# A change to a kernel

A Trainium2 kernel in raw Bass. Each change is traced through the code before it is run; then its result is given, and at the end why.

## The inputs

From the reference program:

~~~python
D_MODEL = 1024
BATCH = 1
SEQ = 512
DEPTH = 2
D_FF = 2816
D_MIX = D_MODEL
HEAD_DIM = 64
N_HEADS = 8
N_KV_HEADS = 2
GROUP = N_HEADS // N_KV_HEADS
ATTN_W = N_HEADS * HEAD_DIM
KV_W = N_KV_HEADS * HEAD_DIM
CONV_CH = D_MIX - ATTN_W
CONV_WIDTH = 31
WINDOW = 128
BLOCK = 128
ROT_DIM = HEAD_DIM // 4
ROPE_THETA = 500000.0
PLE_DIM = 256
EPS = 1e-6
IN_W = ATTN_W + 2 * KV_W + 2 * CONV_CH
SPLITS = (ATTN_W, ATTN_W + KV_W, ATTN_W + 2 * KV_W, ATTN_W + 2 * KV_W + CONV_CH)
N_GDN = 6
N_NSA = 6
N_NSA_KV = 2
NSA_REP = N_NSA // N_NSA_KV
N_SB = 4
D_GDN = N_GDN * HEAD_DIM
D_NSA = N_NSA * HEAD_DIM
D_NSA_KV = N_NSA_KV * HEAD_DIM
D_SB = N_SB * HEAD_DIM
D_MIX_2 = D_GDN + D_NSA + D_SB
GDN_CONV = 4
GDN_CHUNK = 64
CMP_LEN = 32
CMP_STRIDE = 16
CMP_HIDDEN = 128
SEL_BLOCK = 64
SEL_TOPK = 16
WINDOW_2 = 512
Q_BLOCK = 128
FFN_CONV = 3
D_PLE = 256
ROPE_THETA_2 = 10000.0
NEG = -1e30
FORCE_SCORE = 1e4
SPLIT_POINTS = tuple(int(c) for c in np.cumsum(SPLIT_SIZES)[:-1])
def setup_inputs(seed=0):
    out = dict(first_inputs(seed))
    for name, value in second_inputs(seed + 1).items():
        if name != "x":
            out[name + "_2"] = value
    return out
def setup_inputs(seed=0):
    import zlib
    import numpy as np
    out = dict(_drawn_inputs(seed))
    spreads = {}
    factors = {'ffn1_norm': 4.172,
     'attn_out_norm': 2.839,
     'conv_out_norm': 3.582,
     'ffn2_norm': 6.932,
     'ple_norm': 5.36,
     'ln_mix_2': 4.817,
     'gdn_norm_2': 24.156,
     'nsa_pe_k_2': 8.0,
     'nsa_norm_2': 64.0,
     'sb_norm_2': 64.0,
     'ln_ffn_2': 7.29,
     'ln_ple_2': 64.0,
     'ple_norm_2': 180.542,
     'ln_final_2': 167.247,
     'nsa_pe_v_2': 7.651}
    for name, (base, spread) in spreads.items():
        noise = np.random.default_rng([zlib.crc32(name.encode()), seed]).standard_normal(out[name].shape)
        drawn = base * np.exp(spread * noise) if base else spread * noise
        out[name] = jnp.asarray(drawn.astype(out[name].dtype))
    for name, factor in factors.items():
        out[name] = (out[name] * factor).astype(out[name].dtype)
    return out
~~~

## The kernel

This version passes the check below. Parts that the changes do not touch are left out, as marked.

~~~python
import itertools
from contextlib import ExitStack, contextmanager
import numpy as np
import concourse.bass as bass
from concourse import mybir
F32 = mybir.dt.float32
F32R = mybir.dt.float32r
I32 = mybir.dt.int32
ACT = mybir.ActivationFunctionType
ALU = mybir.AluOpType
AX_X = mybir.AxisListType.X
P = 128
T = 512
# ... lines 14 to 25 left out
FFN_UNITS = sum(2 * g + DC for g in GROUPS)
# ... lines 27 to 65 left out
class Layout:
    def __init__(self, nc, start, size):
        self.nc, self.at, self.end = nc, start, start + size
    def __call__(self, name, shape, dt=F32):
        size = 4 * int(np.prod(shape[1:]))
        t = self.nc.alloc_sbuf_tensor_at(name, shape, dt, offset=self.at)
        self.at += (size + 31) // 32 * 32
        assert self.at <= self.end, (name, self.at, self.end)
        return t
CONST = {}
CON_A = 2 * P + 1
def const_columns():
    q = np.arange(P)
    parts = {}
    parts["ident"] = np.eye(P)
    parts["eps"] = np.full((P, 1), EPS)
    parts["mean_d"] = np.full((P, P), 1.0 / D)
    parts["eps2"] = np.full((P, 1), EPS * EPS)
    parts["mean_eps"] = np.full((P, P), EPS / D)
    parts["mean_c"] = np.full((P, P), 1.0 / 512)
    causal = np.where(q[None, :] <= q[:, None], 0.0, NEG)
    parts["band"] = np.concatenate([np.where(q[None, :] > q[:, None], 0.0, NEG), causal], 1)
    r = q % HD
    partner = np.where(r < 8, q + 8, np.where(r < 16, q - 8, q))
    parts["swap1"] = (q[:, None] == partner[None, :]) * 1.0
    f = np.float32(500000.0) ** (-np.arange(0, 16, 2, dtype=np.float32) / np.float32(16))
    parts["freq1"] = np.where(r < 16, f[r % 8], 0.0)[:, None]
    parts["sign1"] = np.where(r < 8, -1.0, np.where(r < 16, 1.0, 0.0))[:, None]
    r2 = q % HD
    parts["swap2"] = (q[:, None] == np.where(r2 < 32, q + 32, q - 32)[None, :]) * 1.0
    f2 = np.float32(10000.0) ** (-np.arange(32, dtype=np.float32) / np.float32(32))
    parts["freq2"] = f2[r2 % 32][:, None]
    parts["sign2"] = np.where(r2 < 32, -1.0, 1.0)[:, None]
    parts["head_sum"] = (q[:, None] // HD == q[None, :] // HD) * 1.0
    parts["causal"] = np.concatenate([np.zeros((P, 3 * P)), causal], 1)
    parts["seen"] = np.where(q[:, None] <= q[None, :], 0.0, NEG)
    parts["before"] = np.where(q[:, None] < q[None, :], 0.0, NEG)
    parts["neg_tri"] = np.where(q[:, None] >= q[None, :], -1.0, 0.0)
    parts["neg_one"] = np.full((P, P), -1.0)
    parts["pick"] = np.concatenate([np.repeat((q % 32 == h)[:, None] * 1.0, P, 1) for h in range(6)], 1)
    parts["pick2"] = np.concatenate([(q[:, None] % 32 == 2 * t + q[None, :] // HD) * 1.0 for t in range(3)], 1)
    for n in range(LEVELS + 1):
        s = 2 ** n
        parts[f"level{n}"] = ((q[:, None] // (2 * s) == q[None, :] // (2 * s)) & (q[:, None] // s % 2 == 0)
                              & (q[None, :] // s % 2 == 1)) * 1.0
    tok = q[:, None] + P * np.arange(NB)[None, :]
    parts["cmp_mask"] = np.where(16 * np.arange(32)[None, None, :] + 31 <= tok[:, :, None], 0.0, NEG).reshape(P, -1)
    parts["cmp_any"] = (tok >= 31) * 1.0
    at, cols = {}, 0
    for k, v in parts.items():
        at[k] = (cols, v.shape[1])
        cols += v.shape[1]
    return at, np.concatenate(list(parts.values()), 1).astype(np.float32)
# ... lines 119 to 127 left out
for _k, _w in [("mix", 8), ("ffn", 8), ("gate", 8), ("ple", 8), ("conv", 36), ("fconv", 132), ("a_log", 1), ("dt", 1),
# ... lines 129 to 133 left out
def build(nc, io, which):
    with ExitStack() as ctx:
# ... lines 136 to 138 left out
        sb = Layout(nc, base, room - 256)
        at, table = const_columns()
        NCONST = table.shape[1]
        h = sb("h", [P, DC, T])
        x_at = sb.at
        xh = sb("xh", [P, DC, T], F32R)
        xl = sb("xl", [P, DC, T], F32R)
        f_at = sb.at
        fh = sb("fh", [P, 8, T], F32R)
        fl = sb("fl", [P, 8, T], F32R)
# ... lines 149 to 154 stand in the diff
        rstd = sb("rstd", [P, T])
        gbuf_at = sb.at
        gbuf = sb("gbuf", [P, T])
        ubuf = sb("ubuf", [P, T])
        sbuf = sb("sbuf", [P, T])
        fbuf = sb("fbuf", [P, T])
        sq = sb("sq", [P, 2, T])
        e_at = sb.at
        e_t = sb("e_t", [P, DC, T])
        gfin = sb("gfin", [P, 24])
        mix_at = sb.at
        small1 = Layout(nc, mix_at, sb.end - mix_at)("small1", [P, NS1])
        small2 = Layout(nc, mix_at, sb.end - mix_at)("small2", [P, NS2])
        acc1 = Layout(nc, f_at, 4096)("acc1", [P, T])
        acc2 = Layout(nc, f_at + 2048, 2048)("acc2", [P, T])
        def c(name):
            a, n = at[name]
            return con[:, a:a + n]
        ps = [ctx.enter_context(nc.psum_tensor(f"ps{k}", [P, 512], F32)) for k in range(8)]
        DB, STAT, BK = ps[0:2], ps[2], ps[3:8]
# ... lines 175 to 180 left out
        def start_block(first, sems):
            with ExitStack() as own:
                s = {n: own.enter_context(nc.semaphore(n)) for n in ["start_in", "start_dve", "start_act"]}
                ids = [v.num for v in s.values()]
                tb = Layout(nc, f_at, 32768)
# ... lines 186 to 189 left out
                with nc.Block() as block:
                    @block.sync
                    def _(sp):
                        n = 2
                        sp.dma_start(posi[:, :], io["pos" + k]).then_inc(s["start_in"], 16)
                        sp.dma_start(con[:, :], io["consts"]).then_inc(s["start_in"], 16)
# ... lines 196 to 253 left out
        def final_norm(gain, out):
            with ExitStack() as own:
                s = {n: own.enter_context(nc.semaphore(n)) for n in ["gain_in", "fin_sq", "fin_sum", "fin_dve", "fin_out"]}
                ids = [v.num for v in s.values()]
                gcol = Layout(nc, f_at, 32768)("gcol" + gain, [P, DC])
# ... lines 259 to 297 left out
        COMMON = ["x_hi", "x_lo",
                  "sq_done", "sq_add", "sq_sum", "stat_read", "act_step", "dve_step", "silu", "ff", "ff_hi", "ff_lo",
# ... lines 300 to 315 left out
        def act_split(act, s, st, i, k):
# ... lines 317 to 319 left out
            nc.scalar.activation(wh[k % 2][:, :], raw[k % 4][:, :], ACT.Copy).then_inc(s["w_hi"], 1)
        def dve_split(dve, s, st, i, k):
            dve.wait_ge(s["w_hi"], i * 4 + (k + 1))
            nc.vector.tensor_tensor(wl[k % 2][:, :], raw[k % 4][:, :], wh[k % 2][:, :].bitcast(F32),
                                    ALU.subtract).then_inc(s["w_lo"], 1)
# ... lines 325 to 355 left out
        def act_tile(act, s, st, j, gain, n, dst=xh):
            scale = 1.0 if isinstance(gain, str) else gain[:, j:j + 1]
            nc.scalar.activation(dst[:, j, :], h[:, j, :], ACT.Copy, scale=scale).then_inc(s["x_hi"], 1)
# ... lines 359 to 383 left out
        def dve_tile(dve, s, st, j, gain, n, hi=xh, lo=xl):
            dve.wait_ge(s["x_hi"], n + 1)
            scale = 1.0 if isinstance(gain, str) else gain[:, j:j + 1]
            nc.vector.scalar_tensor_tensor(lo[:, j, :], h[:, j, :], scale,
                                           hi[:, j, :].bitcast(F32), ALU.mult, ALU.subtract).then_inc(s["x_lo"], 1)
# ... lines 389 to 514 left out
        def act_swiglu(act, s, st, i, k, chunk, n, g8, size):
# ... lines 516 to 520 left out
            nc.scalar.activation(fh[:, chunk, :], fbuf[:, :], ACT.Copy).then_inc(s["ff_hi"], 1)
# ... lines 522 to 524 left out
            v.tensor_tensor(gbuf[:, :], DB[k % 2][:, :], rstd[:, :], ALU.mult).then_inc(s["bank"], 1)
            dve_split(dve, s, st, i, k + 2)
            dve.wait_ge(s["unit"], i * 4 + (k + 2))
            v.tensor_tensor(ubuf[:, :], DB[(k + 1) % 2][:, :], rstd[:, :], ALU.mult).then_inc(s["bank"], 1)
# ... lines 529 to 535 left out
        def block1():
# ... lines 537 to 543 left out
            with ExitStack() as own:
# ... lines 545 to 593 left out
                for layer in range(DEPTH):
# ... lines 595 to 598 left out
                    with nc.Block() as block:
                        @block.sync
                        def _(sp):
                            if first:
                                sp.dma_start(raw[0][:, :], stream(0)[0]).then_inc(s["raw0"], 16)
                                for q in range(4):
                                    sp.dma_start(h[:, 2 * q:2 * q + 2, :], io["x"][:, 2 * q:2 * q + 2])\
                                        .then_inc(s[f"h_in{q}"], 16)
                                    if q == 0:
                                        sp.dma_start(con[:, 0:CON_A], io["consts"][:, 0:CON_A]).then_inc(s["con_a"], 16)
                                for u in range(1, 4):
                                    sp.dma_start(raw[u][:, :], stream(0)[u]).then_inc(s[f"raw{u}"], 16)
                                sp.dma_start(con[:, CON_A:], io["consts"][:, CON_A:]).then_inc(s["con_in"], 16)
# ... lines 612 to 652 left out
                        def _(pe):
                            st = Count()
                            mm = nc.tensor.matmul
# ... lines 656 to 717 left out
                            def values(m):
                                b = m // 4
                                keys = 1 if b == 0 else 2
                                pe.wait_ge(s["pt_ready"], m + 1)
                                if m % 4 == 0 and b >= 2:
                                    pe.wait_ge(s["o_ready"], b - 1)
                                for e in range(2):
                                    hd = m % 4 * 2 + e
                                    for kb in range(keys):
                                        last = mm((BK[3], DB[0])[b % 2][:, hd * HD:(hd + 1) * HD],
                                                  pt[:, m % 2, e, kb * P:(kb + 1) * P],
                                                  v_tok[:, b - keys + 1 + kb, hd // 4 * HD:hd // 4 * HD + HD],
                                                  start=(kb == 0), stop=(kb == keys - 1))
                                last.then_inc(s["pv_mm"], 1)
# ... lines 732 to 780 left out
                            mm(STAT[:, :], c("mean_d"), e_sum, start=True, stop=True).then_inc(s["e_mm"], 1)
# ... lines 782 to 816 left out
                        def _(act):
                            st = Count(w_hi=o + (not first))
                            A = nc.scalar.activation
                            if first:
                                act.dma_start(small[:, :], io["small1"][layer]).then_inc(s["small_in"], 16)
# ... lines 822 to 831 left out
                            act.dma_start(p_t[:, :, :], io["p1"][layer]).then_inc(s["p_in"], 16)
                            done = built = 0
                            for n in range(14):
                                if n < 13:
                                    act_split(act, s, st, 0, o + U1_IN + n + 2)
                                if n < 8 and n % 2 == 0:
                                    act.wait_ge(s["bank"], o + U1_IN + n + 1)
                                    A(sbuf[:, :], v_t[:, :], ACT.Sigmoid).then_inc(s["gate"], 1)
# ... lines 840 to 846 left out
                            A(p_hi[:, :, :], p_t[:, :, :], ACT.Copy).then_inc(s["p_hi"], 1)
# ... lines 848 to 903 left out
                            for q in range(CT):
                                act.wait_ge(s["conv_normed"], q + 1)
                                A(fh[:, 4 + q, :], y[:, q, :], ACT.Copy).then_inc(s["conv_hi"], 1)
# ... lines 907 to 944 left out
                            for n in range(DC):
# ... lines 946 to 948 left out
                                A(sbuf[:, :], DB[n % 2][:, :], ACT.Sigmoid).then_inc(s["sig"], 1)
# ... lines 950 to 960 left out
                        def _(dve):
# ... lines 962 to 976 left out
                                v.tensor_tensor(fbuf[:, :], buf[:, :], cos[:, :], ALU.mult).then_inc(s["dve_step"], 1)
# ... lines 978 to 999 left out
                            for n in range(14):
# ... lines 1001 to 1017 left out
                                if n < 8 and n % 2 == 1:
                                    dve.wait_ge(s["gate"], n // 2 + 1)
# ... lines 1020 to 1064 left out
                            def finish(b):
                                cols = slice(b * H1, (b + 1) * H1)
# ... lines 1067 to 1081 left out
                            def attn_lo(b):
                                dve.wait_ge(s["attn_hi"], b + 1)
                                cols = slice(b * P, (b + 1) * P)
                                v.tensor_tensor(fl[:, 0:4, cols],
                                                TAIL[b][:, :].rearrange("p (c t) -> p c t", c=4),
                                                fh[:, 0:4, cols].bitcast(F32), ALU.subtract).then_inc(s["attn_lo"], 1)
                            scale(0)
                            for m in range(PAIRS):
# ... lines 1090 to 1097 left out
                                if m == 1:
                                    dve.wait_ge(s["p_hi"], 1)
                                    v.tensor_tensor(p_lo[:, :, :], p_t[:, :, :], p_hi[:, :, :].bitcast(F32),
                                                    ALU.subtract).then_inc(s["p_lo"], 1)
# ... lines 1102 to 1113 left out
                                if m == 7:
                                    dve.wait_ge(s["mean_mm"], 1)
                                    for q in range(CT):
                                        v.tensor_tensor(y[:, q, :], y[:, q, :], STAT[:, :], ALU.subtract)\
# ... lines 1118 to 1138 left out
                            for q in range(CT):
                                dve.wait_ge(s["conv_hi"], q + 1)
                                v.tensor_tensor(fl[:, 4 + q, :], y[:, q, :], fh[:, 4 + q, :].bitcast(F32),
                                                ALU.subtract).then_inc(s["conv_lo"], 1)
# ... lines 1143 to 1178 left out
                                v.tensor_tensor(gbuf[:, :], sbuf[:, :], e_t[:, n, :], ALU.mult).then_inc(s["bank"], 1)
# ... lines 1180 to 1188 left out
                    nc.gpsimd.sem_clear(range(min(ids), max(ids) + 1))
                    nc.all_engine_barrier()
        def block2():
# ... lines 1192 to 1198 stand in the diff
                              "z_mm", "z_abs", "z_ln", "z_sp", "e_mm", "e_exp", "sbo_mm", "sb_done",
                              "w1_in", "dup_in", "dup_ready",
                              "hid_zero", "hid_mm", "hid", "cmp_mm", "cmp_kv", "cs_mm", "cs_sub",
# ... lines 1202 to 1205 left out
            with ExitStack() as own:
                s = {n: own.enter_context(nc.semaphore(n)) for n in names}
                ids = [v.num for v in s.values()]
                s.update(flow)
                m = Layout(nc, mix_at, sb.end - mix_at)
                small = small2
                m.at += -(-4 * NS2 // 32) * 32
                gl_ = Layout(nc, m.at, 32768)
                gh, gl = (gl_(f"gate2{n}", [P, DC, T], F32R) for n in ("hi", "lo"))
                small_end = m.at
# ... lines 1216 to 1218 left out
                tok_at = m.at
                tok = m("tok", [P, 4, NB, P])
                rows_t = m("rows_t", [P, T])
                rows_k = m("rows_k", [P, NB, P])
                o_all = Layout(nc, e_at, 16384)("o_all", [P, NB, D])
                cbuf = m("cbuf", [P, 2, T + 3])
                ybuf = m("ybuf", [P, T])
                f = Layout(nc, f_at, 32768)
# ... lines 1227 to 1232 stand in the diff
                    return small[:, o:o + n]
                gtaps = g("conv").rearrange("p (c j) -> p c j", c=9)
                ftaps = g("fconv").rearrange("p (c j) -> p c j", j=3)
# ... lines 1236 to 1241 left out
                def act_conv_pair(act, s, st, i, k, chunk, n, g8, size):
                    w = chunk * 2 + 2 * g8
                    def first_tap(half):
                        act.wait_ge(s["bank"], i * 4 + (k + half + 1))
                        nc.scalar.activation((ybuf, ubuf)[half][:, :], cbuf[:, half, 3:], ACT.Copy,
# ... lines 1247 to 1261 left out
                    nc.scalar.activation(fh[:, chunk, :], fbuf[:, :], ACT.Copy).then_inc(s["ff_hi"], 1)
                def dve_conv_pair(dve, s, st, i, k, chunk, n, g8, size):
                    v = nc.vector
                    w = chunk * 2 + 2 * g8
                    def remainder(chunk, n):
                        dve.wait_ge(s["ff_hi"], n + 1)
                        v.tensor_tensor(fl[:, chunk, :], fbuf[:, :], fh[:, chunk, :].bitcast(F32), ALU.subtract)\
# ... lines 1269 to 1297 left out
                a = Layout(nc, x_at, 32768)
                hd2 = lambda layout_, name: [layout_(f"{name}{n}", [P, NB, P]) for n in range(2)]
                a_at = a.at
# ... lines 1301 to 1303 left out
                p_l = Layout(nc, a_at, 8192)
                p_hi = p_l("p_hi2", [P, 2, T], F32R)
                p_lo = p_l("p_lo2", [P, 2, T], F32R)
                tri_t = [hd2(a, "tri_t"), hd2(Layout(nc, tok_at, 4096), "tri_u")]
                b2_ = Layout(nc, gbuf_at, 12288)
# ... lines 1309 to 1314 left out
                eg, egl, bet, beg = (tiny[:, n * 24:(n + 1) * 24].rearrange("p (b h) -> p b h", b=NB) for n in range(4))
                last = tiny[:, 96:108].rearrange("p (t b) -> p t b", t=3)
                hsum = tiny[:, 200:264].rearrange("p (b h) -> p b h", b=NB)
                gate_w = tiny[:, 128:200].rearrange("p (b c) -> p b c", b=NB)
                g6 = rows_t[0:6, :]
                ALL = slice(0, P)
                def by_head(ap):
                    return ap.rearrange("p b (h d) -> p b h d", d=HD)
                def col_bc(ap, shape):
                    return ap.unsqueeze(len(shape) - 1).to_broadcast(shape)
                def col_bc_mid(ap):
                    return ap.unsqueeze(2).to_broadcast([P, 2, HN, 32])
                soft, ones = cbuf[0:6, 0, 3:], cbuf[0:6, 1, 3:]
                def pe_rows(pe, s):
                    mm, tr = nc.tensor.matmul, nc.tensor.transpose
                    pe.wait_ge(s["g_rows"], 1)
                    for b in range(NB):
                        tr(BK[2][:, b * P:(b + 1) * P], rows_t[:, b * P:(b + 1) * P], c("ident"))
                    for t in range(GT):
                        ins = mm(BK[3][:, 4 * t:4 * t + 4], c("pick2")[0:6, t * P:(t + 1) * P], g6[:, P - 1::P],
                                 start=True, stop=True)
                    ins.then_inc(s["rows_mm"], 1)
# ... lines 1337 to 1345 stand in the diff
                    st.up("act_step")
# ... lines 1347 to 1352 stand in the diff
                    A(eg, rows_k[:, :, 0:6], ACT.Exp).then_inc(s["act_step"], 1)
                    st.up("act_step")
                    A(egl, rows_k[:, :, 96:102], ACT.Exp).then_inc(s["tok_exp"], 1)
                    A(last, BK[3][:, 0:12].rearrange("p (t b) -> p t b", t=3), ACT.Exp).then_inc(s["last_exp"], 1)
                def dve_soft(dve, s, st):
                    v = nc.vector
                    dve.wait_ge(s["bank"], o + 1)
                    v.tensor_scalar(soft, rows_t[0:6, :], g("dt")[0:6, :], None, ALU.add)\
# ... lines 1361 to 1364 left out
                def dve_rows(dve, s, st):
# ... lines 1366 to 1375 left out
                    for b in range(NB):
                        v.tensor_tensor_scan(g6[:, blk_of(b)], ones[:, blk_of(b)], soft[:, blk_of(b)],
# ... lines 1378 to 1380 left out
                    gb = g6.rearrange("p (b t) -> p b t", b=NB)
                    v.tensor_tensor(rows_t[96:102, :].rearrange("p (b t) -> p b t", b=NB),
                                    gb[:, :, P - 1:P].to_broadcast([6, NB, P]), gb, ALU.subtract)\
                        .then_inc(s["g_rows"], 1)
                def dve_row_toks(dve, s, st):
                    v = nc.vector
                    dve.wait_ge(s["rows_mm"], 1)
# ... lines 1388 to 1400 stand in the diff
                SQUARES = {1: 3, 2: 4, 4: 5, 8: 6, 10: 0, 15: 7, 16: 1}
                SQ_ORDER = (3, 4, 5, 6, 0, 7, 1, 2)
                cl = Layout(nc, f_at + 18432, 14336)
# ... lines 1404 to 1408 left out
                def blk_of(b):
                    return slice(b * P, (b + 1) * P)
# ... lines 1411 to 1418 left out
                def pre_reader(t, i):
                    if i < READS:
                        return "pre_read", READS * t + i + 1
# ... lines 1422 to 1427 stand in the diff
                    back = 4 if t == 0 else 1
                    if (t, i) == (1, 0):
                        pe.wait_ge(s["pre_read"], READS)
                    if i >= back or t:
# ... lines 1432 to 1441 stand in the diff
                        for b in range(NB):
                            ins = mm(bank[:, blk_of(b)], qkv[r, 3 + t, blk_of(b)],
                                     kb_t[r, blk_of(b)] if i % 2 else qkv[r, t, blk_of(b)], start=True, stop=True)
                    elif i < 9:
# ... lines 1446 to 1452 stand in the diff
                        for b in range(NB):
                            ins = tr(bank[:, blk_of(b)], tri_t[t % 2][hd][:, b, :], c("ident"))
                    ins.then_inc(s["pre_mm"], 1)
                def dve_pre(dve, s, st, t, i):
                    v = nc.vector
                    sh = [P, NB, 2, HD]
                    h2 = slice(2 * t, 2 * t + 2)
# ... lines 1460 to 1464 left out
                    elif i < 3:
                        for b in range(NB):
                            ins = v.scalar_tensor_tensor(dec[i - 1][:, b, :], bank[:, blk_of(b)],
                                                         rows_k[:, b, 2 * t + i - 1:2 * t + i], c("seen"),
                                                         ALU.subtract, ALU.add)
# ... lines 1470 to 1482 left out
                    elif i == 8:
                        v.tensor_tensor(heads4(qkv[:, 6 + t, :]), heads4(bank), col_bc(bet[:, :, h2], sh), ALU.mult)\
                            .then_inc(s["pre_read"], 1)
                def dve_tri0(dve, s, st, t):
                    for hd in range(2):
                        dve.wait_ge(s["low0"], 2 * t + hd + 1)
                        nc.vector.tensor_tensor(tri_t[t % 2][hd][:, :, :],
                                                c("ident").unsqueeze(1).to_broadcast([P, NB, P]), dec[hd][:, :, :],
                                                ALU.subtract).then_inc(s["tri0"], 1)
# ... lines 1492 to 1500 left out
                def act_tri0(act, s, st, t):
                    for hd in range(2):
                        act.wait_ge(s["pre_mm"], PIECES * t + 11 + hd)
                        nc.scalar.activation(tri[hd][:, :, :], view(pre_bank(t, 10 + hd)), ACT.Copy)\
# ... lines 1505 to 1528 left out
                def act_mid(act, s, st, t, lv):
                    for hd in range(2):
# ... lines 1531 to 1534 left out
                        nc.scalar.activation(mid[hd][:, :, :], view(DB[hd]), ACT.Copy).then_inc(s["u_ready"], 1)
                def act_turned(act, s, st, t, lv):
                    for hd in range(2):
                        act.wait_ge(s["tt_mm"], (t * (LEVELS - 1) + lv - 1) * 2 + hd + 1)
                        nc.scalar.activation(tri[hd][:, :, :], view(DB[hd]), ACT.Copy).then_inc(s["tri_ready"], 1)
                def dve_upper(dve, s, st, t, lv):
                    for hd in range(2):
                        dve.wait_ge(s["v_mm"], turn(t, lv, hd) + 1)
                        x = tri_t[t % 2][hd]
                        nc.vector.tensor_tensor(x[:, :, :], x[:, :, :], view(DB[hd]), ALU.subtract)\
# ... lines 1545 to 1559 left out
                def pe_uw(pe, s, t):
# ... lines 1561 to 1565 left out
                    for hd in range(2):
                        cols = slice(hd * HD, hd * HD + HD)
# ... lines 1568 to 1612 left out
                def pe_sb_logits(pe, s, hd):
                    mm = nc.tensor.matmul
# ... lines 1615 to 1670 left out
                def act_sb_late(act, s, st, phase):
                    hd, k = divmod(phase, 4)
                    if k == 0 and hd < HS:
                        act.wait_ge(s["z_abs"], 3 * hd + 3)
                        nc.scalar.activation(az[:, :], az[:, :], ACT.Exp, scale=-1.0).then_inc(s["act_step"], 1)
                        act.wait_ge(s["act_step"], st.up("act_step"))
# ... lines 1677 to 1747 left out
                def pe_cmp(pe, s):
                    mm = nc.tensor.matmul
# ... lines 1750 to 1777 left out
                def pe_cmp_out(pe, s, qb):
                    mm = nc.tensor.matmul
# ... lines 1780 to 1822 left out
                def act_dup(act, s):
                    act.wait_ge(s["post_done"], 1)
                    act.wait_ge(s["bank"], o + 3)
                    for k in range(2):
                        src = roped[:, 0, :] if k == 0 else vc_t[:, :]
                        for gr in range(2):
                            for half in range(2):
                                act.dma_start(dup[k][half * HD:half * HD + HD, gr, :],
                                              src[gr * HD:gr * HD + HD, :]).then_inc(s["dup_in"], 16)
                def act_hidden(act, s, st):
# ... lines 1833 to 1835 left out
                    A(hid[:, 0:2, 0:NCMP], BK[4][:, 0:62].rearrange("p (g n) -> p g n", g=2), ACT.Silu)\
                        .then_inc(s["act_step"], 1)
                    act.wait_ge(s["act_step"], st.up("act_step"))
# ... lines 1839 to 1846 left out
                def act_cmp_copy(act, s, st):
                    act.wait_ge(s["ct_mm"], 1)
                    nc.scalar.activation(et_a[:, :], BK[3][:, :], ACT.Copy).then_inc(s["ct_ready"], 1)
# ... lines 1850 to 1856 left out
                def dve_dup(dve, s, st, k):
                    dve.wait_ge(s["dup_in"], 128)
# ... lines 1859 to 1874 left out
                def dve_cmp(dve, s, st):
# ... lines 1876 to 1879 left out
                        v.tensor_copy(kc2[r, gr, 0:NCMP], STAT[r, 0:NCMP]).then_inc(s["dve_step"], 1)
                        st.up("dve_step")
                    for q in range(4):
                        r = slice(32 * q, 32 * q + 32)
                        v.tensor_copy(v_a[r, q, :], STAT[r, 64:128]).then_inc(s["dve_step"], 1)
                        st.up("dve_step")
                    v.tensor_copy(v_b2[0:32, 0, :], STAT[0:32, 64:128]).then_inc(s["dve_step"], 1)
                    st.up("dve_step")
                    v.tensor_copy(v_b2[32:64, 1, :], STAT[32:64, 64:128]).then_inc(s["cmp_kv"], 1)
                def dve_cmp_scores(dve, s, st):
                    v = nc.vector
                    for b in range(2):
# ... lines 1892 to 1898 left out
                        v.tensor_reduce(mx_c[:, 12 * b:12 * b + 12], flat, AX_X, ALU.max).then_inc(s["dve_step"], 1)
                        dve.wait_ge(s["dve_step"], st.up("dve_step"))
                        v.tensor_tensor(flat, flat, col_bc(mx_c[:, 12 * b:12 * b + 12], [P, 12, 32]), ALU.subtract)\
                            .then_inc(s["cs_sub"], 1)
                wc = wgt_c.rearrange("p (q r g) -> p q r g", q=NB, r=3)
                def dve_cmp_turn(dve, s, st):
# ... lines 1905 to 1911 left out
                    v.tensor_tensor(wc, wc, gate_w[:, :, 0:HN].rearrange("p q (g r) -> p q r g", g=2), ALU.mult)\
# ... lines 1913 to 1942 left out
                def dve_out(dve, s, st, m_):
# ... lines 1944 to 1949 left out
                    v.tensor_tensor(wgt[:, 0:HN], wgt[:, 0:HN], gate_w[:, qb, HN * (kind + 1):HN * (kind + 2)],
# ... lines 1951 to 1991 left out
                def act_hi(act, s, st, p_):
                    q = HEADS[p_]
                    if q < GT:
                        act.wait_ge(s["mix_gate"], q + 1)
                        nc.scalar.activation(fh[:, q, :], gated(q), ACT.Copy).then_inc(s["mix_hi"], 1)
                    else:
                        act.wait_ge(s["o_mm"], p_ + 1)
                        nc.scalar.activation(fh[:, q, :], H_BANK[p_ % 3][:, :], ACT.Copy,
                                             scale=g("head_norm")[:, q:q + 1]).then_inc(s["mix_hi"], 1)
                def dve_lo(dve, s, st, p_):
                    q = HEADS[p_]
                    dve.wait_ge(s["mix_hi"], p_ + 1)
                    if q < GT:
                        nc.vector.tensor_tensor(fl[:, q, :], gated(q), fh[:, q, :].bitcast(F32), ALU.subtract)\
                            .then_inc(s["mix_lo"], 1)
                    else:
                        nc.vector.scalar_tensor_tensor(fl[:, q, :], H_BANK[p_ % 3][:, :], g("head_norm")[:, q:q + 1],
                                                       fh[:, q, :].bitcast(F32), ALU.mult, ALU.subtract)\
                            .then_inc(s["mix_lo"], 1)
                def pe_ple(pe, s, n):
                    mm = nc.tensor.matmul
# ... lines 2013 to 2019 left out
                    for q in range(2):
                        col = (n % 4 * 2 + q) * P
                        w_h, w_l = wh[u % 2][:, col:col + P], wl[u % 2][:, col:col + P]
                        mm(PLE_BANK[n % 2][:, :], w_h, p_hi[:, q, :], start=(q == 0), stop=False)
                        mm(PLE_BANK[n % 2][:, :], w_h, p_lo[:, q, :], start=False, stop=False)
                        ins = mm(PLE_BANK[n % 2][:, :], w_l, p_hi[:, q, :], start=False, stop=(q == 1))
                    ins.then_inc(s[ple_mm(n)[0]], 1)
                def pe_mix(pe, s):
# ... lines 2028 to 2033 stand in the diff
                        pe_pre(pe, s, 0, i)
                    pe_sb(pe, s, 0)
# ... lines 2036 to 2089 left out
                def act_mix(act, s, st):
# ... lines 2091 to 2098 left out
                    for t in range(GT):
                        for lv in range(1, LEVELS + 1):
# ... lines 2101 to 2117 left out
                            if slot == 14:
                                act.dma_start(p_t[:, :, :], io["p2"][layer]).then_inc(s["p_in"], 16)
# ... lines 2120 to 2125 left out
                    A(p_hi[:, :, :], p_t[:, :, :], ACT.Copy).then_inc(s["p_hi"], 1)
# ... lines 2127 to 2215 left out
                for layer in range(DEPTH):
                    i_block = blocks.index((2, layer))
                    o, first = at_unit[i_block], i_block == 0
                    after = layer + 1 < DEPTH
                    joined = which == 0 and layer == 0
                    made, sums = DC * first, first
                    with nc.Block() as block:
# ... lines 2223 to 2246 left out
                        def _(pe):
                            st = Count()
                            mm = nc.tensor.matmul
                            def post(p_):
# ... lines 2251 to 2258 left out
                                if kind == "rope":
                                    ins = mm(BK[p_ % 2][:, :], c("swap2"), buf[:, :], start=True, stop=True)
# ... lines 2261 to 2265 left out
                            for n in range(len(IN2)):
# ... lines 2267 to 2270 left out
                                for q in range(DC):
# ... lines 2272 to 2274 left out
                                    if n == 0 and q == 4 and joined:
                                        mm(BK[0][:, :], c("mean_d"), acc2[:, :], start=True, stop=False)
                                        mm(BK[0][:, :], c("mean_eps"), acc1[:, :], start=False, stop=True)
# ... lines 2278 to 2302 left out
                                if 0 <= q < 6:
# ... lines 2304 to 2306 left out
                                    mm(BK[0][:, :], c("head_sum"), sq[:, q % 2, :], start=True, stop=True)\
# ... lines 2308 to 2329 left out
                        def _(act):
                            st = Count(w_hi=o + (not first))
                            A = nc.scalar.activation
                            if first:
                                act.dma_start(small[:, :], io["small2"][layer]).then_inc(s["small_in"], 16)
# ... lines 2335 to 2339 left out
                            for n in range(len(IN2)):
# ... lines 2341 to 2348 left out
                                if n == 0:
                                    act.dma_start(w1k[:, :, :], io["w1c"][layer, 0]).then_inc(s["w1_in"], 16)
                                    act.dma_start(w1v[:, :, :], io["w1c"][layer, 1]).then_inc(s["w1_in"], 16)
                                if n == 1:
                                    act_rows(act, s, st)
# ... lines 2354 to 2359 stand in the diff
                                    act_cmp_copy(act, s, st)
                                if n == 15:
                                    act_item(act, s, st, 0)
# ... lines 2363 to 2365 left out
                                if 0 <= arg < 9:
# ... lines 2367 to 2369 left out
                                    A(ybuf[:, :], cbuf[:, arg % 2, 3:], ACT.Copy, scale=gtaps[:, arg, 3:4])\
# ... lines 2371 to 2417 left out
                            act_ffn(act, s, st, o + U2_FFN, 0, g("gate"), made + 8, made + 16, act_conv_pair, 3,
                                    3, gh)
                            if after:
                                act.wait_ge(s["x_lo"], made + 16)
                                act.dma_start(small[:, :], io["small2"][layer + 1]).then_inc(s["small_in"], 16)
# ... lines 2423 to 2428 left out
                            for n in range(DC):
# ... lines 2430 to 2434 left out
                                A(sbuf[:, :], (gbuf, ubuf)[n % 2][:, :], ACT.Sigmoid).then_inc(s["sig"], 1)
# ... lines 2436 to 2444 left out
                        def _(dve):
# ... lines 2446 to 2475 left out
                            def evict(n):
# ... lines 2477 to 2484 left out
                                else:
                                    dst = {"rows": rows_t[:, :], "conv": cbuf[:, arg % 2, 3:], "z": z_t[:, arg % 3, :],
# ... lines 2487 to 2492 left out
                                    v.tensor_tensor(dst, src, rstd[:, :], ALU.mult).then_inc(s["bank"], 1)
# ... lines 2494 to 2511 left out
                            for n in range(len(IN2)):
# ... lines 2513 to 2541 left out
                                if n == 4:
                                    dve_row_toks(dve, s, st)
# ... lines 2544 to 2549 stand in the diff
                                if 0 <= n - 1 - CONV_AT < 9:
                                    taps(n - 1 - CONV_AT)
# ... lines 2552 to 2593 left out
                            dve_ffn(dve, s, st, o + U2_FFN, 0, g("gate"), made + 8, 1.0, dve_conv_pair, 3, gh, gl)
# ... lines 2595 to 2630 left out
def tiles(w):
    L, K, N = w.shape
    return w.reshape(L, K // P, P, N // P, P).transpose(0, 3, 2, 1, 4).reshape(L, N // P, P, K // P * P)
def ffn_stream(gate_up, down):
    gu, parts, at = tiles(gate_up), [], 0
    for n in GROUPS:
        for j in range(at, at + n):
            parts += [gu[:, j:j + 1], gu[:, FC + j:FC + j + 1]]
        d = tiles(down[:, at * P:(at + n) * P])
        parts.append(np.pad(d, ((0, 0), (0, 0), (0, 0), (0, UW - n * P))))
        at += n
    return parts
def ple_stream(w):
    t = tiles(w)
    L = t.shape[0]
    return [t.reshape(L, 2, 4, P, 2 * P).transpose(0, 1, 3, 2, 4).reshape(L, 2, P, UW)]
def cols(v):
    return v.reshape(v.shape[0], -1, P).transpose(0, 2, 1)
def rows(v):
    return np.broadcast_to(v[:, None, :], (v.shape[0], P, v.shape[1]))
def layout(i, which):
# ... lines 2652 to 2672 left out
    if which in (0, 2):
        w = i["w_in_2"]
        edges = np.cumsum([0, 384, 384, 384, 384, 6, 6, 384] + [128] * 6 + [18, 256, 256, 256])
# ... lines 2676 to 2682 stand in the diff
            + ple_stream(i["w_ple_2"]) + [tiles(i["w_out_2"])] + ffn_stream(i["w_up_2"], i["w_down_2"])
            + [tiles(i["w_ple_gate_2"])], 1)
        conv = i["gdn_conv_2"].transpose(0, 2, 1).reshape(DEPTH, 9, P, 4).transpose(0, 2, 1, 3).reshape(DEPTH, P, 36)
        fc = i["ffn_conv_2"].transpose(0, 2, 1).reshape(DEPTH, 2, FC, P, 3).transpose(0, 3, 2, 1, 4)
        head = lambda v: np.pad(v, ((0, 0), (0, P - 6)))[:, :, None]
# ... lines 2688 to 2702 left out
def kernel(**inputs):
# ... lines 2704 to 2707 left out
    io = {k[3:]: nc.dram_tensor(k, v.shape, mybir.dt.from_np(v.dtype), kind="ExternalInput").ap()
# ... lines 2709 to 2714 left out
~~~

## The check

Each version is built for the chip and then run in the instruction-level simulator with its race detector on. The run must end, and the outputs must be finite and agree with the reference within bounds. A version can fail by a data race, a semaphore race, a deadlock, NaN or inf, wrong values, a read of memory that it has not written, or a refusal by the build. The simulator fills memory that was never written with NaN and refuses most reads of bytes that still belong to an earlier tile.

## Change 1, to the kernel above

~~~diff
--- before.py
+++ after.py
@@ -149,6 +149,7 @@
         raw = [sb(f"raw{k}", [P, UW]) for k in range(4)]
         wh = [sb(f"wh{k}", [P, UW], F32R) for k in range(2)]
         wl = [sb(f"wl{k}", [P, UW], F32R) for k in range(2)]
+        con_at = sb.at
         con = sb("con", [P, NCONST])
         cos = sb("cos", [P, T])
         sin = sb("sin", [P, T])
@@ -1192,7 +1193,7 @@
             names = COMMON + ["tap0", "conv_done", "z_ready", "post_mm", "post_done", "p_in", "p_hi", "p_lo",
                               "ple_mm", "ple_ev", "sig", "out_done", "gate_conv",
                               "l2_mm", "l2_root", "l2_done", "l2_sq", "sp_a", "g_rows", "g_exp",
-                              "rows_mm", "tok_ready", "tok_exp", "last_exp", "kb_ready",
+                              "rows_mm", "row_hi", "row_lo", "tok_ready", "tok_exp", "last_exp", "kb_ready",
                               "pre_mm", "pre_read", "dec", "low0", "tri0", "eg_ready", "qg_ready",
                               "b_ready", "u_mm", "u_ready", "v_mm", "inv_ready", "tt_mm", "tri_ready",
                               "uw_mm", "uw_ready", "vn_mm", "vn_ready", "os_mm", "s_state", "o_copy",
@@ -1227,6 +1228,8 @@
                 qkv = f("qkv", [P, 9, T])
                 roped = f("roped", [P, 6, T])
                 vc_t = f("vc_t", [P, T])
+                pick_r = Layout(nc, con_at + 4 * at["pick"][0], 9 * 4 * P)("pick_r", [P, 9 * P], F32R)
+                rows_s = Layout(nc, f.at - 2048, 2048)("rows_s", [P, T], F32R)
                 p_t = Layout(nc, small_end + 6144, 4096)("p_t2", [P, 2, T])
                 def g(name):
                     o, n = SMALL2[name]
@@ -1337,9 +1340,9 @@
                 def act_rows(act, s, st):
                     A = nc.scalar.activation
                     act.wait_ge(s["bank"], o + 1)
-                    A(rows_t[32:38, :], rows_t[32:38, :], ACT.Sigmoid).then_inc(s["act_step"], 1)
+                    A(rows_t[64:70, :], rows_t[64:70, :], ACT.Sigmoid).then_inc(s["act_step"], 1)
                     st.up("act_step")
-                    A(rows_t[64:82, :], rows_t[64:82, :], ACT.Sigmoid).then_inc(s["act_step"], 1)
+                    A(rows_t[32:50, :], rows_t[32:50, :], ACT.Sigmoid).then_inc(s["act_step"], 1)
                     st.up("act_step")
                     act.wait_ge(s["sp_a"], 1)
                     A(ybuf[0:6, :], ybuf[0:6, :], ACT.Exp).then_inc(s["act_step"], 1)
@@ -1347,6 +1350,18 @@
                     A(tiny[0:6, 110:111], g("a_log")[0:6, :], ACT.Exp).then_inc(s["act_step"], 1)
                     act.wait_ge(s["act_step"], st.up("act_step"))
                     A(ybuf[0:6, :], ybuf[0:6, :], ACT.Ln, bias=1.0).then_inc(s["g_exp"], 1)
+                def act_row_hi(act, s):
+                    act.wait_ge(s["g_rows"], 1)
+                    act.wait_ge(s["rows_mm"], 1)
+                    x, y = at["pick"][0], at["pick2"][0]
+                    nc.scalar.activation(pick_r[:, :], con[:, x:y + 3 * P], ACT.Copy).then_inc(s["row_hi"], 1)
+                    act.wait_ge(s["dup_in"], 128)
+                    nc.scalar.activation(rows_s[0:96, :], rows_t[0:96, :], ACT.Copy).then_inc(s["row_hi"], 1)
+                def dve_row_lo(dve, s):
+                    dve.wait_ge(s["row_hi"], 2)
+                    for r in (0, 64):
+                        nc.vector.tensor_tensor(rows_s[r + 32:r + 64, :], rows_t[r:r + 32, :],
+                                                rows_s[r:r + 32, :].bitcast(F32), ALU.subtract).then_inc(s["row_lo"], 1)
                 def act_row_exps(act, s, st):
                     A = nc.scalar.activation
                     act.wait_ge(s["tok_ready"], 1)
@@ -1388,13 +1403,14 @@
                     v.tensor_copy(rows_k[:, :, :], BK[2][:, :].rearrange("p (b f) -> p b f", b=NB))\
                         .then_inc(s["tok_ready"], 1)
                     dve.wait_ge(s["tok_ready"], 1)
-                    v.tensor_copy(bet, rows_k[:, :, 32:38]).then_inc(s["dve_step"], 1)
+                    v.tensor_copy(bet, rows_k[:, :, 64:70]).then_inc(s["dve_step"], 1)
                     st.up("dve_step")
-                    v.tensor_copy(gate_w, rows_k[:, :, 64:82]).then_inc(s["dve_step"], 1)
+                    v.tensor_copy(gate_w, rows_k[:, :, 32:50]).then_inc(s["dve_step"], 1)
                     dve.wait_ge(s["dve_step"], st.up("dve_step"))
                     dve.wait_ge(s["tok_exp"], 1)
                     v.tensor_tensor(beg, bet, eg, ALU.mult).then_inc(s["kb_ready"], 1)
                 PIECES, READS = 12, 9
+                G_ROWS, B_ROWS = slice(0, 64), slice(64, P)
                 OFF = [0, 512, 896, 1152, 1280]
                 HEADS = (3, 4, 6, 7, 0, 1, 5, 2)
                 HSUM = {0: 0, 1: 2, 3: 4, 4: 6, 5: 8, 6: 10, 7: 12, 2: 14}
@@ -1422,6 +1438,9 @@
                     if i == READS:
                         return "eg_ready", t + 1
                     return "tri_ready", PIECES * t + i - READS
+                def picked(name, n, r):
+                    first_col = at[name][0] - at["pick"][0] + n * P
+                    return pick_r[r, first_col:first_col + P]
                 def pe_pre(pe, s, t, i):
                     mm, tr = nc.tensor.matmul, nc.tensor.transpose
                     bank = pre_bank(t, i)
@@ -1432,10 +1451,10 @@
                         name, value = pre_reader(t, i - back) if i >= back else pre_reader(t - 1, i - back + PIECES)
                         pe.wait_ge(s[name], value)
                     if i == 0:
-                        ins = mm(bank[:, :], c("pick2")[32:38, t * P:(t + 1) * P], rows_t[32:38, :], start=True, stop=True)
+                        ins = mm(bank[:, :], picked("pick2", t, B_ROWS), rows_s[B_ROWS, :], start=True, stop=True)
                     elif i < 3:
                         hd = 2 * t + i - 1
-                        ins = mm(bank[:, :], c("pick")[0:6, hd * P:(hd + 1) * P], g6, start=True, stop=True)
+                        ins = mm(bank[:, :], picked("pick", hd, G_ROWS), rows_s[G_ROWS, :], start=True, stop=True)
                     elif i < 7:
                         r = slice((i - 3) // 2 * HD, (i - 3) // 2 * HD + HD)
                         pe.wait_ge(s["pre_read"], READS * t + 1)
@@ -1446,7 +1465,7 @@
                         for b in range(NB):
                             ins = tr(bank[:, blk_of(b)], qkv[:, (3 if i == 7 else 6) + t, blk_of(b)], c("ident"))
                     elif i == 9:
-                        ins = mm(bank[:, :], c("pick2")[0:6, t * P:(t + 1) * P], g6, start=True, stop=True)
+                        ins = mm(bank[:, :], picked("pick2", t, G_ROWS), rows_s[G_ROWS, :], start=True, stop=True)
                     else:
                         hd = i - 10
                         pe.wait_ge(s["tri0"], 2 * t + hd + 1)
@@ -2028,6 +2047,7 @@
                     pe.wait_ge(s["l2_done"], 6)
                     pe.wait_ge(s["z_ready"], 4)
                     pe.wait_ge(s["last_exp"], 1)
+                    pe.wait_ge(s["row_lo"], 2)
                     pe.wait_ge(s["kb_ready"], 1)
                     pe.wait_ge(s["bank"], o + len(IN2))
                     for i in range(3):
@@ -2354,6 +2374,8 @@
                                 if n == 4:
                                     act_row_exps(act, s, st)
                                     act_dup(act, s)
+                                if n == 6:
+                                    act_row_hi(act, s)
                                 if n == 9:
                                     act_hidden(act, s, st)
                                 if n == 13:
@@ -2544,6 +2566,7 @@
                                 if n in (6, 7):
                                     dve_dup(dve, s, st, n - 6)
                                 if n == 8:
+                                    dve_row_lo(dve, s)
                                     dve_zero(dve, s, st)
                                 if n == 10:
                                     dve_cmp(dve, s, st)
@@ -2676,7 +2699,7 @@
         part = [w[:, :, x:y] for x, y in zip(edges[:-1], edges[1:])]
         gq, gk, gv, gz, ga, gb, nq, kc, vc, ks, vs, kw, vw, gate, sq, sk, sv = part
         rows_w = np.zeros((DEPTH, D, P), w.dtype)
-        rows_w[:, :, 0:6], rows_w[:, :, 32:38], rows_w[:, :, 64:82] = ga, gb, gate
+        rows_w[:, :, 0:6], rows_w[:, :, 64:70], rows_w[:, :, 32:50] = ga, gb, gate
         nq = nq.reshape(DEPTH, D, 2, 3, HD).transpose(0, 1, 3, 2, 4).reshape(DEPTH, D, 384)
         a["w2"] = np.concatenate(
             [tiles(x) for x in (rows_w, kc, vc, ks, vs, kw, vw, nq, gq, gk, gv, gz, sq, sk, sv)]
~~~

### Trace

1. Hunks in order.
 - `con_at = sb.at` records the address of `con`.
 - `row_hi` and `row_lo` join block2's names.
 - `pick_r` (F32R) lies over part of `con`; `rows_s` (F32R, 2048 bytes) lies at `f.at - 2048`.
 - `act_rows`: the two sigmoids swap to rows 64:70 and 32:50.
 - New `act_row_hi` and `dve_row_lo`.
 - `dve_row_toks`: `bet` and `gate_w` read the swapped columns.
 - `G_ROWS`, `B_ROWS` and `picked` are added.
 - `pe_pre`: pieces 0, 1, 2 and 9 use F32R operands with K = 64.
 - `pe_mix` waits `row_lo` ≥ 2.
 - ACT calls the new function at n = 6, DVE at n = 8.
 - The host packing of `rows_w` follows the swap.

2. Does `pick_r` cover exactly pick and pick2? Widths before "pick" sum as ident 128, eps 1, mean_d 128, eps2 1, mean_eps 128, mean_c 128, band 256, swap1 128, freq1 and sign1 2, swap2 128, freq2 and sign2 2, head_sum 128, causal 512, then four of 128: 2182. The byte offset is 8728, a multiple of 4. The Trainium skill asks only that an operand start at a multiple of its element size, so the 24-byte remainder against 32 breaks no stated rule. "pick" has 6·128 = 768 columns and "pick2" follows with 384: 1152, which equals `9 * P`. The size 4608 is a multiple of 32, so the `Layout` assertion holds. In `picked("pick2", t, ...)` the first column is 768 + 128t, at most 1024, ending at 1152.

3. Who writes `pick_r` before PE reads it? `nc.scalar.activation(pick_r[:, :], con[:, x:y + 3 * P], ACT.Copy)` runs in place, element for element, with equal width. The remaining fp32 reader shown is `mm(BK[3]..., c("pick2")[0:6, ...], g6[:, P - 1::P])`, whose last instruction raises `rows_mm`; ACT waits `rows_mm` ≥ 1. Matmuls finish in program order, so the transposes and earlier matmuls are covered too. The table holds 0 and 1, which survive conversion.

4. Is `con` loaded when ACT reads it? PE's transposes already used `c("ident")`, and `rows_mm` follows them. The lines holding the wait on the constant load are left out; `pe_rows` needed pick2 before the change as well, and ACT reads behind it.

5. Where is `rows_s`? `f` starts at `f_at`: qkv 9·2048 = 18432, roped 12288 to 30720, `vc_t` 2048 to 32768. So `f.at - 2048` is exactly `vc_t`. Readers of `vc_t` shown: `act_dup`, with k = 1, `src = vc_t`. It issues 2·2·2 = 8 DMAs, each adding 16: 128. `act.wait_ge(s["dup_in"], 128)` is the full total, so no partial completion can satisfy it, and the DMA warning about intermediate counts does not bite. The eviction that wrote `vc_t` is behind `bank` ≥ o + 3 in `act_dup`, earlier on ACT. The overwrite is ordered against both.

6. Could later owners of those bytes clobber `rows_s` while pieces for t = 1, 2 still read it? Two candidates exist. `fl[:, 7, :]` starts at 16384 + 7·2048 = 30720, the same bytes; its writer `dve_lo` with q = 7 waits `mix_hi`, behind `o_mm` ≥ 4. `fh` shares bytes with qkv: `fh[:, 5]` is qkv row 5, the k input of t = 2, so this stage must lie late for the passing code, though q = 7 itself touches only qkv row 7. `cl = Layout(nc, f_at + 18432, 14336)` is the other: its capacity ends at 32768, so it may reach `vc_t`. Its allocations are left out, and so are the calls ordering `dve_lo`. Neither overlap in time is established by the printed lines; this stays open as the main uncertainty.

7. Are the values right? ACT writes `rows_s[0:96]` from `rows_t[0:96]`. DVE then sets, for r = 0, `rows_s[32:64] = rows_t[0:32] - rows_s[0:32]`; for r = 64, `rows_s[96:128] = rows_t[64:96] - rows_s[64:96]`. So partitions 0:64 hold g high then g low, and 64:128 hold beta high then low. The tables test `q % 32`, so head h picks q = h and q = h + 32 in `G_ROWS`, and 64 + h and 96 + h in `B_ROWS`: high plus low. Rows 6:32 and 70:96 come from zero columns of `rows_w`, hence zero, and no unwritten row enters the sum. The gates ACT copies into `rows_s[32:50]` are replaced by the remainder before PE reads.

8. Legality of the new operands. ACT starts at partition 0 with 96 rows, or 32 and 64 with 18 and 6. Each DVE subtraction has both SBUF inputs in the same start quadrant (0, then 64), so the different-quadrant hang class does not arise; only the output quadrant differs, and `rows_t[96:102]` is already written that way from partition 0. Both matmul operands start at 0 or 64 together, are F32R, and write 512 columns, one bank. `rows_s` and `pick_r` are both written through F32R outputs.

9. Are the inputs of `act_row_hi` complete? `g_rows` comes from the last DVE write, which reads g6 after the scan; the wait between them is in left-out lines. Sigmoids of rows 64:70 and 32:50 raise `act_step`, and the later `act.wait_ge(s["act_step"], st.up("act_step"))` covers both. ACT's n = 6 call is later in program order. `dve_row_lo` waits `row_hi` ≥ 2, so the ACT write of 32:64 is finished before DVE overwrites it. `pe_mix` waits `row_lo` ≥ 2, covering both subtractions and, through DVE's wait, `pick_r`.

10. Can it deadlock? ACT at n = 6 needs `g_rows`, `rows_mm` and `dup_in`. `act_row_exps` at n = 4 already waited `tok_ready`, which follows `rows_mm`, and the DMAs were issued at n = 4. None needs DVE at n = 8. DVE at n = 8 needs ACT at n = 6, and DVE's calls at n = 6 and 7 wait `dup_in`, not ACT's n = 6 work. The order is acyclic.

11. Semaphores: `row_hi` has two increments, both ACT; `row_lo` two, both DVE; each is waited only at 2. Both are in `names`, which gives block2's `ids`.

12. Is the swap consistent everywhere printed? Host: gb at 64:70, gate at 32:50. Sigmoids match; after the transpose `bet` takes 64:70 and `gate_w` takes 32:50. Columns 96:102 for `egl` and 0:6 for `eg` are untouched, because `rows_t` is never overwritten by the split.

13. Weighing: no printed line produces a fault. The riskiest access is ACT's write of `rows_s` over `vc_t`, closed for its known readers by `act.wait_ge(s["dup_in"], 128)`. The residual doubt is a later tenant of these 2048 bytes, which would show as a data race on PE's reads for t = 1 or 2. The forecast is a pass.

Verdict before the run: it passes the check (chance of passing: 70 in 100).

### Result

The version was refused by the build.

~~~text
AssertionError: SBUF tensor pick_r_15428 offset=139928 not aligned to 32
  line 2734, in kernel: build(nc, io, WHICH)
  line 2653, in build: block2()
  line 1231, in block2: pick_r = Layout(nc, con_at + 4 * at["pick"][0], 9 * 4 * P)("pick_r", [P, 9 * P], F32R)
  line 71, in __call__: t = self.nc.alloc_sbuf_tensor_at(name, shape, dt, offset=self.at)
~~~

## Why change 1 failed

Another version passed the same check. Against the failing version (the hunks that bear on the fault; 4 others are left out):

~~~diff
--- before.py
+++ after.py
@@ -102,6 +102,7 @@
     parts["before"] = np.where(q[:, None] < q[None, :], 0.0, NEG)
     parts["neg_tri"] = np.where(q[:, None] >= q[None, :], -1.0, 0.0)
     parts["neg_one"] = np.full((P, P), -1.0)
+    parts["pad"] = np.zeros((P, -sum(v.shape[1] for v in parts.values()) % 8))
     parts["pick"] = np.concatenate([np.repeat((q % 32 == h)[:, None] * 1.0, P, 1) for h in range(6)], 1)
     parts["pick2"] = np.concatenate([(q[:, None] % 32 == 2 * t + q[None, :] // HD) * 1.0 for t in range(3)], 1)
     for n in range(LEVELS + 1):
~~~

The rule comes from the message: an SBUF tensor's offset must be a multiple of 32. The SBUF page asks for alignment to the element size, which 4 bytes satisfies, so the build's allocator is stricter.

`pick_r = Layout(nc, con_at + 4 * at["pick"][0], ...)` takes its start from a column count. The parts before "pick" total 2182 columns: 1670 through "causal", then 512 for "seen", "before", "neg_tri" and "neg_one". That gives 8728 bytes, which is 272·32 + 24. The reported 139928 is 4372·32 + 24, so `con_at` is 131200, a multiple of 32, and the whole remainder comes from the table. `Layout.__call__` rounds only the size, with `(size + 31) // 32 * 32`; the given start goes unchanged to `alloc_sbuf_tensor_at`, which asserts.

In the passing kernel "pick" was only a column slice of `con`, not a tensor with its own address. The repair's `parts["pad"]` adds -2182 mod 8 = 2 zero columns, so "pick" begins at 2184 columns, 8736 bytes, 273·32. This cures the refusal: the address becomes legal, and `at` is built from the same dictionary, so every later index follows.

On a chip. The build refuses this version, so no program exists and nothing reaches a chip.

The trace in hindsight. Step 2 went wrong. Its sum, 2182 columns and 8728 bytes, is right and it even named "the 24-byte remainder against 32". It then closed the matter because the element-size rule "breaks no stated rule", assuming that the builder's allocator asks no more than that skill page. Its remark that the `Layout` assertion holds is true, but that assertion checks only the end of the region and says nothing of the start.

The printed code pointed the other way. `Layout.__call__` rounds each size up to 32, and `m.at += -(-4 * NS2 // 32) * 32` does so by hand after `small`. The printed hand-placed starts, such as `f_at + 18432` and `f_at + 2048`, add multiples of 32 to their base. `pick_r` is the printed start formed from a table column index.

Step 13's "no printed line produces a fault" falls with it. Steps 3 to 12 concern a program that was never built, so no run of this version tests them. The open question of step 6 was no named fault.

To carry over. When a change places a new SBUF tensor at an address computed from a column index, reduce that offset modulo 32, because this builder refuses other offsets even where the operand is element-aligned.
